# A change to a kernel

A Trainium2 kernel in raw Bass. Each change is traced through the code before it is run; then its result is given, and at the end why.

## The inputs

From the reference program:

~~~python
D_MODEL = 1024
BATCH = 1
SEQ = 512
DEPTH = 1
CTX_LEN = 256
GRID_W = 64
N_HEADS = 16
N_KV_HEADS = 4
GROUP = N_HEADS // N_KV_HEADS
HEAD_DIM = D_MODEL // N_HEADS
ATTN_WIDTH = N_HEADS * HEAD_DIM
KV_WIDTH = N_KV_HEADS * HEAD_DIM
WINDOW = 128
Q_BLOCK = 128
ROPE_BASE = 10000.0
CONV_WIDTH = D_MODEL
CONV_SIZE = 3
N_EXPERTS = 16
EXPERT_FF = D_MODEL
CAPACITY_FACTOR = 2
N_MOD = 6
IN_WIDTH = ATTN_WIDTH + 2 * KV_WIDTH + 3 * CONV_WIDTH + 2 * D_MODEL
EPS = 1e-6
NEG_INF = -1e30
GMLP_WIDTH = 768
GMLP_GROUPS = 4
GMLP_GROUP_DIM = GMLP_WIDTH // GMLP_GROUPS
GMLP_CHUNK = 128
HEAD_DIM_2 = 64
HEADS_PER_GROUP = 4
DILATED_GROUPS = ((128, 1), (512, 4), (2048, 16))
N_ATTN_GROUPS = 3
N_ATTN_HEADS = N_ATTN_GROUPS * HEADS_PER_GROUP
ATTN_WIDTH_2 = N_ATTN_HEADS * HEAD_DIM_2
ATTN_OUT_WIDTH = HEADS_PER_GROUP * HEAD_DIM_2
ATTN_BLOCK = 128
ROPE_THETA = 500000.0
ROT_DIM = HEAD_DIM_2 // 4
N_BRANCHES = 2
D_FF = 2816
CONV_WIDTH_2 = 3
_drawn_inputs = setup_inputs
def setup_inputs(seed=0):
    out = dict(first_inputs(seed))
    for name, value in second_inputs(seed + 1).items():
        if name != "x":
            out[name + "_2"] = value
    return out
def setup_inputs(seed=0):
    import zlib
    import numpy as np
    out = dict(_drawn_inputs(seed))
    spreads = {}
    factors = {'ctx': 3.696,
     'norm1_g': 5.212,
     'attn_sink': 8.0,
     'norm2_g': 6.415,
     'mix_norm_g_2': 4.801,
     'gmlp_norm_g_2': 8.0,
     'ffn_norm_g_2': 11.121,
     'conv_b_2': 31.946,
     'final_norm_g_2': 8.07}
    for name, (base, spread) in spreads.items():
        noise = np.random.default_rng([zlib.crc32(name.encode()), seed]).standard_normal(out[name].shape)
        drawn = base * np.exp(spread * noise) if base else spread * noise
        out[name] = jnp.asarray(drawn.astype(out[name].dtype))
    for name, factor in factors.items():
        out[name] = (out[name] * factor).astype(out[name].dtype)
    return out
~~~

## The kernel

This version passes the check below. Parts that the changes do not touch are left out, as marked.

~~~python
from contextlib import ExitStack
import numpy as np
import concourse.bass as bass
from concourse import mybir
P = 128
T = 512
D = 1024
L = 256
NE = 16
CAP = 64
FF = 2816
F32 = mybir.dt.float32
F32R = mybir.dt.float32r
BF16 = mybir.dt.bfloat16
I32 = mybir.dt.int32
ALU = mybir.AluOpType
ACT = mybir.ActivationFunctionType
AX = mybir.AxisListType
TWO_PI_INV = 0.15915494309189535
MAGIC = 12582912.0
C_COS, C_SIN, C_IOTA, C_FREQ, C_SIGN, C_ID = 0, 512, 1024, 1088, 1089, 1090
C_END = C_ID + 128
M_PREV, M_NEXT, M_ID = 0, 128, 256
# ... lines 24 to 26 left out
def two_pi_parts():
    parts, rest = [], 2.0 * np.pi
    for shift in (9, 21, 33):
        p = np.floor(rest * 2.0**shift) / 2.0**shift
        parts.append(float(p))
        rest -= p
    parts.append(float(np.float32(rest)))
    return parts
class Queues:
    def __init__(self, nc, ctx):
        self.nc = nc
        self.eng = {"pe": nc.tensor, "act": nc.scalar, "dve": nc.vector, "pool": nc.gpsimd, "sp": nc.sync}
        self.items = {k: [] for k in self.eng}
        self.sem = {k: ctx.enter_context(nc.semaphore(f"s_{k}")) for k in ("pe", "act", "dve", "pool")}
        self.count = {k: 0 for k in self.sem}
        self.seen = {k: {} for k in self.eng}
        self.ctx = ctx
        self.n_sems = 0
    def wait(self, e, tokens):
        for t in tokens:
            if t is None:
                continue
            if isinstance(t, list):
                self.wait(e, t)
                continue
            name, sem, value = t
            if self.seen[e].get(name, 0) >= value:
                continue
            self.seen[e][name] = value
            self.items[e].append(lambda sem=sem, value=value, e=e: self.eng[e].wait_ge(sem, value))
    def op(self, e, fn, *tokens, inc=True):
        self.wait(e, tokens)
        if inc:
            self.count[e] += 1
            sem = self.sem[e]
            self.items[e].append(lambda: fn(self.eng[e]).then_inc(sem, 1))
            return (e, sem, self.count[e])
        self.items[e].append(lambda: fn(self.eng[e]))
        return None
    def new_sem(self, name):
        return [name, self.ctx.enter_context(self.nc.semaphore(name)), 0]
    def dma(self, e, out, in_, s, *tokens):
        self.wait(e, tokens)
        s[2] += 16
        value, sem = s[2], s[1]
        self.items[e].append(lambda: self.eng[e].dma_start(out, in_).then_inc(sem, 16))
        return (s[0], sem, value)
    def load(self, out, in_, token):
        self.items["sp"].append(lambda: self.eng["sp"].dma_start(out, in_).then_inc(token[1], 16))
    def emit(self, e):
        for f in self.items[e]:
            f()
def build(nc, a, out):
    with ExitStack() as top:
        q = Queues(nc, top)
        sc = ExitStack()
        def sb(name, cols, dt=F32, stack=top, parts=P):
            return stack.enter_context(nc.sbuf_tensor(name, [parts, cols], dt))
        ps = top.enter_context(nc.psum_tensor("ps", [P, 8 * 512], F32))
        def bank(b, lo=0, hi=512):
            return ps[:, b * 512 + lo:b * 512 + hi]
        free = {b: None for b in range(8)}
        def mm(o, l, r, start, stop, *tokens, inc=False):
            return q.op("pe", lambda e: e.matmul(o, l, r, start=start, stop=stop, skip_group_check=True),
                        *tokens, inc=inc)
        def tr(o, i, ident, *tokens, inc=False):
            return q.op("pe", lambda e: e.transpose(o, i, ident), *tokens, inc=inc)
        def act(o, i, f, *tokens, bias=None, scale=None, accum=None):
            kw = {}
            if bias is not None:
                kw["bias"] = bias
            if scale is not None:
                kw["scale"] = scale
            if accum is not None:
                kw["accum_out"] = accum
            return q.op("act", lambda e: e.activation(o, i, f, **kw), *tokens)
        def tt(o, x, y, op, *tokens, e="dve"):
            return q.op(e, lambda g: g.tensor_tensor(o, x, y, op), *tokens)
        def ts(o, x, s1, s2, op0, op1, *tokens, e="dve"):
            return q.op(e, lambda g: g.tensor_scalar(o, x, s1, s2, op0, op1), *tokens)
        def ts1(o, x, s1, op0, *tokens, e="dve"):
            return q.op(e, lambda g: g.tensor_scalar(o, x, s1, None, op0), *tokens)
        def stt(o, x, s, y, op0, op1, *tokens):
            return q.op("dve", lambda g: g.scalar_tensor_tensor(o, x, s, y, op0, op1), *tokens)
        def cp(o, x, *tokens, e="dve"):
            return q.op(e, lambda g: g.tensor_copy(o, x), *tokens)
        NS = 4
        ring = [sb(f"ring{i}", 2048) for i in range(NS)]
        slot_sems = [q.new_sem(f"slot{i}") for i in range(NS)]
        slots = [(ring[i], slot_sems[i]) for i in range(NS)]
        slabs = []
        class Slab:
            def __init__(self, src, nk, cols, slot, after):
                self.src, self.nk, self.cols, self.slot = src, nk, cols, slot
                self.after = after
                sem = slot[1]
                sem[2] += 16
                self.token = (sem[0], sem[1], sem[2])
                self.raw = slot[0][:, 0:nk * cols].rearrange("p (k n) -> p k n", n=cols)
                self.released = None
                self.split = None
                self.steps = prepare_steps(self)
        def slab(src, nk, cols, pool=None, after=None):
            use = pool or slots
            s = Slab(src, nk, cols, use[slab.n % len(use)], after)
            slab.n += 1
            last = slab.last.get(s.slot[1][0])
            s.prev = last
            slab.last[s.slot[1][0]] = s
            slabs.append(s)
            return s
        slab.n = 0
        slab.last = {}
        def rows(w, k0, nk, c0, nc_):
            return w[k0 * P:(k0 + nk) * P, c0:c0 + nc_].rearrange("(k p) n -> p k n", p=P)
        wsp = []
        wfree = [None, None]
        state = {"nsplit": 0}
        def prepare(s):
            for _ in s.steps:
                pass
# ... lines 148 to 164 left out
        def advance():
            soon[:] = [g for g in soon if next(g, soon) is not soon]
        def ahead(s):
            prepare(s)
            k = plan.index(s)
            if k + 1 < len(plan) and slabs.index(plan[k + 1]) <= slabs.index(s) + 3:
                prepare(plan[k + 1])
        lb = {"banks": [0, 1], "n": 0}
        def next_bank():
            b = lb["banks"][lb["n"] % len(lb["banks"])]
            lb["n"] += 1
            return b
        late = []
        def flush():
            run = late[:]
            late.clear()
            for f in run:
                f()
        def lin_t(*args):
            for _ in lin_steps(*args):
                pass
        def lin_wide(s, hh, hl, N, evac, *tokens):
            ahead(s)
            nm = s.cols // P
# ... lines 189 to 201 left out
            for m in range(nm):
                free[bs[m]] = evac(m, bank(bs[m], 0, N), done[m - nm])
        def lin_steps(parts, hh, hl, N, evac, *tokens):
            nm = parts[0].cols // P
            tot = sum(s.nk for s in parts)
# ... lines 207 to 210 left out
            for n, s in enumerate(parts):
# ... lines 212 to 232 left out
                base += s.nk
        def lin_units(s, hh, hl, N, evac, *tokens):
            prepare(s)
            hi, lo, tok, i = s.split
# ... lines 237 to 240 left out
            for m in range(s.cols // P):
# ... lines 242 to 244 left out
                for k in range(s.nk):
# ... lines 246 to 253 left out
                    if k % 2:
                        advance()
                        if near and s not in early and m == 0 and k == 1:
                            soon.append(plan[n].steps)
                        yield
        def lin_n(s, hh, hl, toks, evac, *tokens):
            ahead(s)
            hi, lo, tok, i = s.split
            for n, cols in enumerate(toks):
                b = next_bank()
                o = bank(b, 0, s.cols)
                for k in range(s.nk):
                    w = (free[b], tok) if k == 0 else ()
                    g = [t[k] if isinstance(t, dict) else t for t in tokens]
                    mm(o, hh[:, k, cols], hi[:, k, :], k == 0, False, *w, *g)
                    mm(o, hl[:, k, cols], hi[:, k, :], False, False)
                    t = mm(o, hh[:, k, cols], lo[:, k, :], False, k == s.nk - 1, inc=k == s.nk - 1)
                free[b] = evac(n, o, t)
            wfree[i] = t
        cst = sb("cst", C_END)
        vrow = sb("vrow", 128)
# ... lines 275 to 278 left out
        sink = sb("sink", 16)
        ones = sb("ones", 128)
        onesrow = sb("onesrow", 512)
        epst = sb("epst", 1)
        halfpi = sb("halfpi", 1)
        cT = sb("cT", 16)
        modT = sb("modT", 96)
        gA1 = sb("gA1", 8)
        gAc = sb("gAc", 8)
        gA2 = sb("gA2", 8)
        mrow = sb("mrow", 256, parts=2)
        small = sb("small", 192)
        tb = sb("tb", 1540)
        state["tb"] = None
        X = sb("X", 4096)
        x_d = nc.dram_tensor("x_spill", (P, 4096), F32, kind="Internal").ap()
        s_sp = q.new_sem("s_sp")
        Xv = X[:, :].rearrange("p (c t) -> p c t", t=T)
        s_cst = q.new_sem("s_cst")
        s_id = q.new_sem("s_id")
        s_snk = q.new_sem("s_snk")
        s_vec = q.new_sem("s_vec")
        s_vec2 = q.new_sem("s_vec2")
        s_x = q.new_sem("s_x")
        s_ctx = q.new_sem("s_ctx")
        s_mask = q.new_sem("s_mask")
        s_out = q.new_sem("s_out")
        ident = cst[:, C_ID:C_ID + 128]
        sc1 = ExitStack()
        wsp[:] = [[sb(f"wsp{i}{h}", 2048, F32R, sc1) for h in "hl"] for i in range(2)]
        H = sb("H", 8192, F32R, sc1)
        M = sb("M", 4096, F32, sc1)
        A = sb("A", 4096, F32, sc1)
        KR = sb("KR", 8192, F32R, sc1)
        V = sb("V", 1536, F32, sc1)
        tb2 = sb("tb2", 1024, F32, sc1)
        tbr = sb("tbr", 512, F32R, sc1)
        mk = sb("mk", M_END1, BF16, sc1)
        Hh = H[:, 0:4096].rearrange("p (c t) -> p c t", t=T)
        Hl = H[:, 4096:8192].rearrange("p (c t) -> p c t", t=T)
        def vec_rows(s, dst, *vs):
            r = 0
            t = None
            for v in vs:
                n = v.shape[0]
                t = q.dma("act", dst[r:r + n, :], v, s)
                r += n
            return t
        def r128(v):
            return v.rearrange("(a p) -> a p", p=P)
        t_vec = vec_rows(s_vec, vrow, r128(a["c"][0]), r128(a["c_ctx"]), r128(a["b_mod"][0]), r128(a["norm1_g"][0]),
                         r128(a["norm2_g"][0]), r128(a["final_norm_g"]),
                         a["conv_w"][0].rearrange("k (a p) -> (k a) p", p=P))
        t_id = q.dma("act", ident, a["const_a"][:, C_ID:C_ID + 128], s_id)
        ctok = A[:, 2048:4096].rearrange("p (a d) -> p a d", d=D)
        xtok = M[:, :].rearrange("p (a d) -> p a d", d=D)
        t_ctx = q.dma("act", ctok, a["ctx"][0].rearrange("(a p) d -> p a d", p=P), s_ctx)
        t_x = q.dma("act", xtok, a["x"][0].rearrange("(a p) d -> p a d", p=P), s_x)
        t_vec2 = vec_rows(s_vec2, vrow2, r128(a["mix_norm_g_2"][0]), r128(a["ffn_norm_g_2"][0]),
                          r128(a["final_norm_g_2"]),
                          a["conv_w_2"][0].rearrange("k (a p) -> (k a) p", p=P), r128(a["conv_b_2"][0]))
        t_cst = q.dma("act", cst[:, 0:C_ID], a["const_a"][:, 0:C_ID], s_cst)
        t_sink = q.dma("act", sink[:, :],
                       a["attn_sink"].rearrange("o g j -> o (g j)").to_broadcast([P, 16]), s_snk)
        t_mask = q.dma("pool", mk[:, :], a["const_b"], s_mask)
        t_ones = q.op("pool", lambda e: e.memset(ones[:, :], 1.0 / D))
        t_eps = q.op("pool", lambda e: e.memset(epst[:, :], 1e-6))
        t_onesrow = q.op("pool", lambda e: e.memset(onesrow[:, :], 1.0))
        t = tr(bank(0, 0, 112), vrow[0:112, :], ident[0:112, 0:112], t_id, t_vec, inc=True)
        t_vt1 = cp(vt1[:, :], bank(0, 0, 112), t)
        free[0] = t_vt1
        bmod = vt1[:, 16:64]
        n1g, n2g, fng = vt1[:, 64:72], vt1[:, 72:80], vt1[:, 80:88]
        cw = vt1[:, 88:112]
        cTv = cT[:, :].rearrange("p (k w) -> p k w", w=2)
# ... lines 354 to 356 left out
        def mod_slab(s, n):
# ... lines 358 to 367 left out
            for h in range(2):
                c = 2 * n + h
                t = ts1(modv[:, c, :], bank(b, 256 + 2 * h, 258 + 2 * h), bmod[:, c:c + 1], ALU.add, t2)
            free[b] = t
            return t
# ... lines 373 to 383 left out
            def pe():
                for h in range(2):
                    t2 = mm(bank(5, 256 + h, 257 + h), o[:, h * P:(h + 1) * P], onesrow[:, 0:1], True, True, t,
                            free[5], t_onesrow, inc=h == 1)
                state[("acc2", i)] = t2
                state["mod"] = tt(modv[:, 2 * n:2 * n + 2, 0], bank(5, 256, 258), bmod[:, 2 * n:2 * n + 2], ALU.add,
                                  t2, free[5])
                free[5] = [state["mod"], free[5]] if free[5] else state["mod"]
            sums.append(pe)
        def to_t(src, ntile, dst, t_in):
            for c in range(8):
                b = next_bank()
                for i in range(ntile):
                    t = tr(bank(b, i * P, (i + 1) * P), src[:, i, c * P:(c + 1) * P], ident,
                           *((free[b], t_in, t_id) if i == 0 else ()), inc=i == ntile - 1)
                if c % 2:
                    t = cp(dst[:, c, :], bank(b, 0, ntile * P), t)
                else:
                    t = act(dst[:, c, :], bank(b, 0, ntile * P), ACT.Copy, t)
                t_dst[c] = free[b] = t
        class Norm:
            def __init__(self, b, acc, N=T, weights=None, bufs=None, e="dve", after=None):
                self.b, self.N, self.g, self.n, self.e = b, N, weights, 0, e
                self.acc = acc
                self.bufs = bufs or [tb[:, 0:512], tb[:, 512:1024]]
                after = after or state["tb"]
                self.tok = {0: after, 1: after}
                self.sum = after
            def add(self, c, x, *tokens):
                i = self.n % 2
                o = self.acc if self.n == 0 else self.bufs[i][:, 0:self.N]
                sc_ = None if self.g is None else self.g[:, c:c + 1]
                t = act(o, x, ACT.Square, *tokens, self.sum if self.n == 0 else self.tok[i], scale=sc_)
                self.square, self.squared = o, t
                if self.n:
                    t = self.tok[i] = tt(self.acc, self.acc, o, ALU.add, t, self.sum, e=self.e)
                self.sum = t
                self.n += 1
            def mean(self):
                self.last = mm(bank(self.b, 0, self.N), ones[:, :], self.acc, True, True, self.sum, t_ones,
                               free[self.b], inc=True)
                return self.last
            def root(self, rs, mean=True):
                if mean:
                    self.mean()
                t = act(rs, bank(self.b, 0, self.N), ACT.Sqrt, self.last, t_eps, bias=epst[:, :])
                free[self.b] = t
                self.done = q.op("dve", lambda e: e.reciprocal(rs, rs), t)
                self.rs = rs
        def apply(norm, src, gA, evac, *tokens, dst=None):
            N = norm.N
            last = {0: norm.tok[0], 1: norm.tok[1]}
            for c in range(8):
                o = dst[:, c, :] if dst is not None else tb[:, (c % 2) * 512:(c % 2) * 512 + N]
                t = stt(o, src[:, c, 0:N], gA[:, c:c + 1], norm.rs, ALU.mult, ALU.mult, norm.done, *tokens,
                        last[c % 2])
                state["apply"] = t
                last[c % 2] = evac(c, o, t)
            state["tb"] = [last[0], last[1]]
        def split_to(hh, hl, done, gB=None, after=None):
            def f(c, o, t):
                N = o.shape[-1]
                if gB is not None:
                    t = act(o, o, ACT.Identity, t, bias=gB[:, c:c + 1])
                t1 = act(hh[:, c, 0:N], o, ACT.Copy, t, after)
                t2 = tt(hl[:, c, 0:N], o, hh[:, c, 0:N].bitcast(F32), ALU.subtract, t, t1, after, e="pool")
                done[c] = t2
                return t2
            return f
        w_mod, w_in = a["w_mod"][0], a["w_in"][0]
        s_mod = [slab(rows(w_mod, 0, 8, 256 * n, 256), 8, 256) for n in range(8)]
        def sp_slab(w, k0, nk, c0, ncols=256):
            s = slab(rows(w, k0, nk, c0, ncols), nk, ncols)
            plan.append(s)
            return s
# ... lines 459 to 461 left out
        def q_slab(g, m):
            s_q[g, m] = sp_slab(w_in, 0, 8, 256 * g + P * m, P)
        def mod2_slab():
            n = 8 + len(s_mod2)
            s_mod2.append(slab(rows(w_mod, 0, 8, 256 * n, 256), 8, 256))
# ... lines 467 to 506 left out
        free[5] = t_vt2
# ... lines 508 to 512 left out
        nctx.tok = nx.tok
# ... lines 514 to 519 left out
        Q = KR[:, 6144:8192].rearrange("p (i t) -> p i t", t=T)
        Vx = V[:, 0:1024].rearrange("p (a n) -> p a n", n=256)
        Vc = V[:, 1024:1536].rearrange("p (a n) -> p a n", n=256)
        def twice(src, hi, lo, m, N, t):
            tr_ = tbr[:, 0:N]
            t0 = act(tr_, src, ACT.Copy, t, state.get("tbr"))
            for par in range(2):
                g = 2 * m + par
                r = slice(64 * par, 64 * par + 64)
                for half in (slice(0, 64), slice(64, 128)):
                    t1 = act(hi[half, g, :], src[r, :], ACT.Copy, t)
                    t2 = tt(lo[half, g, :], src[r, :], tr_[r, :].bitcast(F32), ALU.subtract, t0)
            state["tbr"] = t2
            return [t1, t2]
        t_kc = []
        def ev_ck(m, o, t):
            s = tb[:, 0:L]
            t = act(s, o, ACT.Copy, t, state["tb"])
            state["tb"] = twice(s, KCh, KCl, m, L, t)
            t_kc.append(state["tb"])
            return t
        lin_wide(s_ck, Hh, Hl, L, ev_ck, t_ch)
        def ev_cv(n, o, t):
            return cp(Vc[:, n, :], o, t)
# ... lines 544 to 547 left out
        nx.tok = {0: state["tb"], 1: state["tb"]}
        apply(nx, Xv, gA1, split_to(Hh, Hl, t_h, sh1, after=t_ctx_done), t_gA)
# ... lines 550 to 553 left out
        def rope(o, t, cos, sin, mask, after):
            u, w = tb2[:, 0:512], tb2[:, 512:1024]
            t1 = q.op("dve", lambda e: e.stream_shuffle(w, o, mask), t, after)
            t2 = tt(u, o, cos, ALU.mult, t, t_cst, after)
            t3 = tt(w, w, sin, ALU.mult, t1, t_cst, e="pool")
            t4 = tt(u, u, w, ALU.add, t2, t3, e="pool")
            return u, t4, t2
        t_kx = []
        def ev_k(m, o, t):
            u, t4, t2 = rope(o, t, cosT, sinT, half_turn, state.get("tb2"))
            state["tb2"] = twice(u, Kh, Kl, m, T, t4)
            t_kx.append(state["tb2"])
            return t2
# ... lines 567 to 580 left out
        def scores(g, b, jj, t_q):
            lo_, hi_ = max(0, b - 1) * P, min(4, b + 2) * P
            W = hi_ - lo_
# ... lines 584 to 621 left out
        def normalise(job):
            g, b, jj, pn, lo_, nch, t_pn = job
            base, W, pb = 8 * pn, nch * P, pbuf[pn]
            for i in range(2):
                su, es = sm[:, 32 + base + i:33 + base + i], sm[:, 48 + base + i:49 + base + i]
                t = tt(su, su, es, ALU.add, t_pn[i])
                t = q.op("dve", lambda e, su=su: e.reciprocal(su, su), t)
                t_pn[i] = ts1(pb[:, i, 0:W + 256], pb[:, i, 0:W + 256], su, ALU.mult, t, e="dve")
# ... lines 630 to 673 left out
            def ev_u(m, o, t):
                t_u[m] = act(us[:, m, :], o, ACT.Copy, t, t_tb0, prev.get(("z", m)))
                return t_u[m]
            def ev_c(m, o, t):
                c = 2 * g + m
                y = yf[:, c, :]
                t1 = tt(z[:, 1:513], o, us[:, m, :], ALU.mult, t, t_u[m], t_z0, zst["free"])
                prev[("z", m)] = t1
                t = ts1(y, z[:, 0:512], cw[:, c:c + 1], ALU.mult, t1, t_spill)
                t = stt(y, z[:, 1:513], cw[:, 8 + c:9 + c], y, ALU.mult, ALU.add, t)
                t = stt(y, z[:, 2:514], cw[:, 16 + c:17 + c], y, ALU.mult, ALU.add, t)
                prev[("s", m)] = zst["free"] = t
                return t1
            def ev_b(m, o, t):
                c = 2 * g + m
                t_y[c] = tt(yf[:, c, :], yf[:, c, :], o, ALU.mult, t, prev[("s", m)])
                return t_y[c]
# ... lines 691 to 719 left out
        def mods():
            for n in range(16):
                yield from mod_late(s_mod2[n], 8 + n)
        def fills():
            mod_steps, n = mods(), 0
            for g in range(4):
                for _ in between(g):
                    if n % 2 == 0:
                        next(mod_steps, None)
                    n += 1
                    yield
            for _ in mod_steps:
                pass
# ... lines 733 to 776 left out
        Mv = M[:, :].rearrange("p (c t) -> p c t", t=T)
        def gate_pair(sl, hh, hl, toks, put, Hh=Hh, Hl=Hl, hook=None):
            for n in range(len(sl)):
                t_g = {}
                def ev_g(m, o, t):
                    t_g[m] = act(sg[:, m, :], o, ACT.Sigmoid, t, state.get("tb"), prev.get(("sg", m)))
                    return t_g[m]
                def ev_p(m, o, t):
                    t, prev[("sg", m)] = put(2 * n + m, o, sg[:, m, :], t, t_g[m])
                    return t
# ... lines 787 to 791 left out
        def put_first(c, o, s, t, tg):
            t_m[c] = tt(Mv[:, c, :], o, s, ALU.mult, t, tg, t_conv)
            return t_m[c], t_m[c]
# ... lines 795 to 804 left out
        def split_m(c):
            t1 = act(Hh[:, c, :], Mv[:, c, :], ACT.Copy, state["h_done"], t_m[c])
            t_mh[c] = tt(Hl[:, c, :], Mv[:, c, :], Hh[:, c, :].bitcast(F32), ALU.subtract, t1)
        posi = A[:, 2048:2560].bitcast(I32)
        s_pos = q.new_sem("s_pos")
        t_pos = q.dma("act", posi, a["positions_2"].to_broadcast([P, T]), s_pos, t_o[7])
        cos2, sin2 = cst[:, C_COS:C_COS + 512], cst[:, C_SIN:C_SIN + 512]
        ang, tn, nh, nl = (A[:, 512 * i:512 * i + 512] for i in range(4))
        def trig():
            t = cp(ang, posi, t_pos, t_o[7])
            t = ts1(ang, ang, cst[:, C_FREQ:C_FREQ + 1], ALU.mult, t, t_cst)
            yield
            t = ts1(tn, ang, TWO_PI_INV, ALU.mult, t)
            yield
            t = ts1(tn, tn, MAGIC, ALU.add, t)
            yield
            t = ts1(tn, tn, MAGIC, ALU.subtract, t)
            yield
            t = ts(nh, tn, 1.0 / 2048, MAGIC, ALU.mult, ALU.add, t)
            yield
            t = ts(nh, nh, MAGIC, 2048.0, ALU.subtract, ALU.mult, t)
            yield
            t = tt(nl, tn, nh, ALU.subtract, t)
            yield
            for cpart in two_pi_parts():
                for nn in (nh, nl):
                    t = stt(ang, nn, -cpart, ang, ALU.mult, ALU.add, t)
                    yield
            t = ts(ang, ang, float(np.float32(3.1415925)), float(np.float32(-3.1415925)), ALU.min, ALU.max, t)
            yield
            t1 = act(tn, ang, ACT.Abs, t)
            t1 = ts(tn, tn, -1.0, float(np.pi / 2), ALU.mult, ALU.add, t1)
            t = act(sin2, ang, ACT.Sin, t1, state["tb2"])
            t_cs = act(cos2, tn, ACT.Sin, t1, state["tb2"])
            t_sn = ts1(sin2, sin2, cst[:, C_SIGN:C_SIGN + 1], ALU.mult, t_cs)
            angles["t"] = [t_cs, t_sn]
        angles = {}
        trig_steps = trig()
        def put_second(c, o, s, t, tg):
            t = tt(s, o, s, ALU.mult, t, tg)
            for _ in range(4):
                next(trig_steps, None)
            t_m[c] = tt(Mv[:, c, :], Mv[:, c, :], s, ALU.add, t)
            if c > 5:
                split_m(c)
            return t, t_m[c]
        def last_gate():
            state["h_done"] = wfree[s_ga[3][0].split[3]]
            for c in range(6):
                split_m(c)
        gate_pair(s_ga, yh, yl, t_o, put_second, hook=last_gate)
        state["tb"] = [t_m[6], t_m[7]]
        for _ in trig_steps:
            pass
        t_cs, t_sn = angles["t"]
        t_ga = wfree[s_ga[3][1].split[3]]
        sc1.close()
        sc2 = ExitStack()
        XE = sb("XE", 4096, F32, sc2)
        G = sb("G", 2048, F32R, sc2)
        hs = sb("hs", 1024, F32, sc2)
        hT = sb("hT", 1024, F32, sc2)
        Y = sb("Y", 2048, F32, sc2)
        gr = sb("gr", 512, F32, sc2)
        GT = sb("GT", 1024, F32, sc2)
        rth = sb("rth", 512, F32R, sc2)
        rx = [(sb(f"rx{i}", 2048, F32, sc2), q.new_sem(f"slotx{i}")) for i in range(6)]
        HT = sb("HT", 8192, F32R, sc2)
        rx.append((sb("rx6", 2048, F32, sc2), q.new_sem("slotx6")))
        rtl = sb("rtl", 512, F32R, sc2)
        wr = sb("wr", 128, F32, sc2)
        wrg = sb("wrg", 128, F32, sc2)
        af = sb("af", 64, F32, sc2)
        slt = sb("slt", 64, F32, sc2)
        last_p1 = []
        aft_v = [t_att, state["tb2"], state["tbr"], state["scores"]]
        aft_a = [t_sn, t_cs, t_o[7]]
        aft_m = [t_mh[c] for c in range(8)]
        wg, wu, wd = a["w_exp_gate"][0], a["w_exp_up"][0], a["w_exp_down"][0]
        turns = [(rx[6], aft_v), (rx[4], aft_a), (rx[5], aft_a), (rx[2], aft_m), (rx[3], aft_m)]
        first = slab.n
        turns += [(slots[(first + i) % NS], None) for i in range(NS)] + [(rx[0], last_p1), (rx[1], last_p1)]
        s_exp = {}
        xn = {"n": 0}
        def xslab(w, k0):
            slot, after = turns[xn["n"] % len(turns)]
            xn["n"] += 1
            return slab(rows(w, k0, 2, 0, 1024), 2, 1024, pool=[slot], after=after)
        for pr in range(8):
            for e in (2 * pr, 2 * pr + 1):
                s_exp[e, "g"] = [xslab(wg[e], 2 * k) for k in range(4)]
                s_exp[e, "u"] = [xslab(wu[e], 2 * k) for k in range(4)]
            for k in range(4):
                for e in (2 * pr, 2 * pr + 1):
                    s_exp.setdefault((e, "d"), []).append(xslab(wd[e], 2 * k))
        s_wr = q.new_sem("s_wr")
        t_wr = q.dma("act", wr[:, :].rearrange("p (k e) -> p k e", e=16),
                     a["w_router"][0].rearrange("(k p) e -> p k e", p=P), s_wr, aft_v)
        wrv = wr[:, :].rearrange("p (k e) -> p k e", e=16)
        wrgv = wrg[:, :].rearrange("p (k e) -> p k e", e=16)
        t_wrg = tt(wrgv, wrv, gA2[:, :].unsqueeze(2).to_broadcast([P, 8, 16]), ALU.mult, t_wr, t_gA2, aft_v)
        for k in range(8):
            t = mm(ps[0:16, 5 * 512:5 * 512 + 1], wrv[:, k, :], sh2[:, k:k + 1], k == 0, k == 7, t_wr, t_mod,
                   free[5], inc=k == 7)
        lbias = small[0:16, 96:97]
        t_lb = free[5] = cp(lbias, ps[0:16, 5 * 512:5 * 512 + 1], t)
        t_X = {}
        n2 = Norm(7, tb[:, 1024:1536])
        htv = [HT[:, 0:4096].rearrange("p (i d) -> p i d", d=D), HT[:, 4096:8192].rearrange("p (i d) -> p i d", d=D)]
        lb["banks"] = [0, 1, 2, 3]
        rt = {}
        def turn_x(c):
            b = 4 + c % 2
            for i in range(4):
                t = tr(bank(b, i * P, (i + 1) * P), Xv[:, c, i * P:(i + 1) * P], ident, t_X[c], free[b], inc=i == 3)
            v = bank(b).rearrange("p (i d) -> p i d", d=P)
            hi, lo = (h[:, :, c * P:(c + 1) * P] for h in htv)
            t0 = act(hi, v, ACT.Copy, t, t_ga)
            rt["ht"] = free[b] = tt(lo, v, hi.bitcast(F32), ALU.subtract, t0, t_ga)
            rt["lg"] = mm(ps[0:16, 6 * 512:7 * 512], wrgv[:, c, :], Xv[:, c, :], c == 0, c == 7, t_wrg,
                          free[6], inc=c == 7)
        for n in range(4):
            def ev_o(m, o, t):
                c = 2 * n + m
                t_X[c] = stt(Xv[:, c, :], o, g1c[:, c:c + 1], Xv[:, c, :], ALU.mult, ALU.add, t, t_reload)
                n2.add(c, Xv[:, c, :], t_X[c])
                late.append(lambda: turn_x(c))
                return t_X[c]
            lin_t([s_wo[n]], Hh, Hl, T, ev_o, t_mh)
        t_p1 = wfree[s_wo[3].split[3]]
        last_p1.append(t_p1)
        n2.mean()
        flush()
        rs = tb[:, 1024:1536]
        n2.root(rs, mean=False)
        t_ht = rt["ht"]
        lgT = Y[0:16, 0:512]
        t = tt(lgT, ps[0:16, 6 * 512:7 * 512], rs[0:16, :], ALU.mult, rt["lg"], n2.done, last_p1)
        free[6] = t
        t = ts1(lgT, lgT, lbias, ALU.add, t, t_lb)
# ... lines 945 to 952 left out
        free[b] = t
# ... lines 954 to 967 left out
        free[6] = t
# ... lines 969 to 975 left out
        t_slo = tt(slo, slo, sel, ALU.mult, t)
# ... lines 977 to 981 left out
        free[6] = t_slt
# ... lines 983 to 986 left out
        t_xe, t_e, t_Gf = {}, {}, {}
        t_R = {0: [t2]}
        def onehot(o, e0, ne, *tokens):
            return tt(o, iota.unsqueeze(1).unsqueeze(1).to_broadcast([P, 4, ne, 64]),
                      slt3[:, :, e0:e0 + ne].unsqueeze(3).to_broadcast([P, 4, ne, 64]), ALU.is_equal, t_slt, *tokens)
# ... lines 992 to 1019 left out
        def gate_rows(pr):
            g4 = gr[:, :].rearrange("p (i e j) -> p i e j", e=2, j=64)
            t0 = onehot(g4, 2 * pr, 2, gr_st["free"])
            t0 = tt(g4, g4, af3[:, :, 2 * pr:2 * pr + 2].unsqueeze(3).to_broadcast([P, 4, 2, 64]), ALU.mult, t0)
            def pe():
                for i in range(4):
                    t = tr(bank(7, i * P, (i + 1) * P), gr[:, i * P:(i + 1) * P], ident, t0, free[7], inc=i == 3)
                gr_st["free"] = t
                gated[pr] = free[7] = cp(GT[:, (pr % 2) * 512:(pr % 2) * 512 + 512], bank(7), t, last_p1,
                                         gr_st.get(pr - 2))
            return pe
# ... lines 1031 to 1035 left out
        hs_free, hT_free, sil_free = [last_p1, last_p1], [last_p1, last_p1], [state["tb"], state["tb"]]
        Y_free = [last_p1, last_p1]
        t_Y = {}
        def expert(e):
# ... lines 1040 to 1050 left out
            t_e[e] = t
            t1 = act(sil[n], bank(n), ACT.Silu, res["g"], sil_free[n])
            free[n] = t1
            t2 = tt(hsv[n], bank(2 + n), sil[n], ALU.mult, t1, res["u"], hs_free[n])
            free[2 + n] = t2
            sil_free[n] = t2
            return t2
        def turn(e, t2):
            n = e % 2
            for c in range(4):
                t = tr(bank(4, c * P, (c + 1) * P), hsv[n][:, c * P:(c + 1) * P], ident, t2, free[4], inc=c == 3)
            hs_free[n] = t
            t = cp(hT[:, n * 512:(n + 1) * 512], bank(4), t, hT_free[n])
            free[4] = t
            return t
        def down(pr, toks):
            for k in range(8):
                for dh in range(2):
                    for n in range(2):
                        s = s_exp[2 * pr + n, "d"][k // 2]
                        t = mm(bank(5 + dh)[64 * n:64 * n + 64, :], hTv[n][:, k % 4, k // 4, :],
                               s.raw[:, k % 2, dh * 512:(dh + 1) * 512], k == 0, k == 7,
                               s.token, toks[n], free[5 + dh],
                               inc=(k % 2 == 1 and dh == 1) or k == 7)
                        s.released = t
            hT_free[0] = hT_free[1] = t
            n = pr % 2
            t1 = cp(Yv[n][:, 0:512], bank(5), t, Y_free[n])
            free[5] = t1
            t2 = act(Yv[n][:, 512:1024], bank(6), ACT.Copy, t, Y_free[n])
            free[6] = t2
            t_Y[pr] = [t1, t2]
        t_X2 = {}
        def combine(pr, bs=(7,), hook=None):
            for c in range(8):
                b = bs[c % len(bs)]
                t = mm(bank(b), Yv[pr % 2][:, c * P:(c + 1) * P], GT[:, (pr % 2) * 512:(pr % 2) * 512 + 512], True, True,
                       t_Y[pr], gated[pr], free[b],
                       inc=True)
                free[b] = t_X2[c] = stt(Xv[:, c, :], bank(b), g2c[:, c:c + 1], Xv[:, c, :], ALU.mult, ALU.add, t)
                flush()
                if hook:
                    hook(c)
            Y_free[pr % 2] = gr_st[pr] = t
        for pr in range(8):
            ta = expert(2 * pr)
            gates = gate_rows(pr)
            if pr:
                combine(pr - 1)
            tA = turn(2 * pr, ta)
            if pr in (1, 2, 4):
                lb["banks"] = [1, 3, 5, 6]
                gather({1: 1, 2: 2, 4: 3}[pr])
            tb_ = expert(2 * pr + 1)
            gates()
            tB = turn(2 * pr + 1, tb_)
            down(pr, [tA, tB])
        state["tb"] = [sil_free[0], sil_free[1]]
        nf = Norm(0, tb[:, 1024:1536], e="pool")
        wacc = onesrow[:, :]
        fsq = small[:, 112:120]
        t_fsq = tt(fsq, fng, fng, ALU.mult)
        wsum = [t_slo, t_fsq]
        t_Xr = {}
        def squares(c):
            nf.add(c, Xv[:, c, :], t_X2[c])
            if c:
                wsum[:] = [stt(wacc, nf.square, fsq[:, c:c + 1], wacc, ALU.mult, ALU.add, nf.squared, wsum[:])]
            else:
                wsum[:] = [ts1(wacc, nf.square, fsq[:, c:c + 1], ALU.mult, nf.squared, wsum[:])]
            nf.sum = nf.tok[c % 2] = [nf.sum, wsum[0]]
            t_Xr[c] = nf.squared
        combine(7, (7, 4, 2, 3), squares)
        t_p2 = Y_free[1]
        state["tb"] = [nf.tok[0], nf.tok[1]]
        rs1, rs2 = tb[:, 1024:1536], onesrow[:, :]
        t_wm = mm(bank(1), ones[:, :], wacc, True, True, wsum, t_ones, free[1], inc=True)
        nf.mean()
        v = hs[:, 0:512]
        t = ts(v, bank(0), 1e-6, 1e-12, ALU.mult, ALU.add, nf.last, hs_free[0], hs_free[1])
        free[0] = t
        t = free[1] = tt(rs2, v, bank(1), ALU.add, t, t_wm)
        t = act(rs2, rs2, ACT.Sqrt, t)
        t_rs2 = q.op("dve", lambda e: e.reciprocal(rs2, rs2), t)
        nf.root(rs1, mean=False)
        t_rs1 = nf.done
        p2 = [t_p2, t_X2[7], nf.last, t_rs2]
        sc2.close()
        last_slot = {}
        sc3 = ExitStack()
        H = sb("H2", 8192, F32R, sc3)
        Hh = H[:, 0:4096].rearrange("p (c t) -> p c t", t=T)
        Hl = H[:, 4096:8192].rearrange("p (c t) -> p c t", t=T)
        w_in2 = a["w_in_2"][0]
        wsp[:] = [[sb(f"wsq{i}{h}", 2048, F32R, sc3) for h in "hl"] for i in range(2)]
        wfree[:] = [p2, p2]
        def sp3(w, k0, nk, c0, ncols=256):
            s = slab(rows(w, k0, nk, c0, ncols), nk, ncols, pool=slots)
            plan.append(s)
            return s
        s_u = [sp3(w_in2, 0, 8, 256 * n) for n in range(3)]
        s_va = [sp3(w_in2, 0, 8, 768 + 256 * n) for n in range(3)]
        s_g0 = [(sp3(w_in2, 0, 8, 3840 + 256 * n), sp3(a["w_branch_a_2"][0], 0, 6, 256 * n)) for n in range(4)]
        s_v2 = [sp3(w_in2, 0, 8, 3072 + 256 * n) for n in range(3)]
        s_qk2, s_g1 = [], []
        for jj in range(2):
            s_qk2.append([[sp3(w_in2, 0, 8, o + 256 * g + 128 * jj, 128) for o in (1536, 2304)] for g in range(3)])
            early.extend(s for pair in s_qk2[jj] for s in pair)
            s_g1 += [sp3(w_in2, 0, 8, 4864 + 256 * n) for n in (2 * jj, 2 * jj + 1)]
        s_bb = sp3(a["w_branch_b_2"][0], 0, 2, 0, 1024)
        s_wo2 = [sp3(a["w_out_2"][0], 0, 8, 256 * n) for n in range(4)]
        s_up, s_dn = [], []
        wup, wdn = a["w_up_2"][0], a["w_down_2"][0]
        for half in range(2):
            o0 = 1408 * half
            ups = []
            for n in range(6):
                w = 256 if n < 5 else 128
                ups.append((sp3(wup, 0, 8, o0 + 256 * n, w), sp3(wup, 0, 8, FF + o0 + 256 * n, w)))
            s_up.append(ups)
            s_dn.append([(sp3(wdn, 11 * half, 6, 256 * n), sp3(wdn, 11 * half + 6, 5, 256 * n)) for n in range(4)])
        lb["banks"] = [0, 1, 2, 3, 4, 5, 6, 7]
        gg = gA1
        t_gg = tt(gg[:, :], fng, mixg, ALU.mult, t_rs2)
        t_h = {}
        nf.rs, nf.done = rs2, t_rs2
        prepare(s_u[0])
        prepare(s_u[1])
        apply(nf, Xv, gg, split_to(Hh, Hl, t_h, after=p2), t_gg)
        t_N = {}
        for c in range(8):
            t_N[c] = stt(Xv[:, c, :], Xv[:, c, :], fng[:, c:c + 1], rs1, ALU.mult, ALU.mult, state["apply"], t_Xr[c],
                          t_rs1)
        state["tb"].append(t_N[7])
        scm = ExitStack()
        M2 = sb("M2", 4096, F32, scm)
        Mv = M2[:, :].rearrange("p (c t) -> p c t", t=T)
        scy = ExitStack()
        yah = sb("yah", 3072, F32R, scy)
        yal = sb("yal", 3072, F32R, scy)
        yahv = yah[:, :].rearrange("p (c t) -> p c t", t=T)
        yalv = yal[:, :].rearrange("p (c t) -> p c t", t=T)
        scg = ExitStack()
        ug = sb("ug", 3072, F32, scg)
        vg = sb("vg", 3072, F32, scg)
        gb = sb("gb", 768, F32, scg)
        ws = sb("ws", 512, F32, scg)
        wsT = sb("wsT", 512, F32, scg)
        bs = sb("bs", 512, F32, scg)
        s_g = q.new_sem("s_g")
        t_gl = q.dma("act", gb[:, :], a["gmlp_norm_g_2"].to_broadcast([P, 768]), s_g, p2)
        t_gl = q.dma("act", ws[:, :].rearrange("p (g s) -> p g s", s=P), a["w_spatial_2"][0].rearrange("g t s -> t g s"), s_g)
        t_gl = q.dma("act", bs[:, :], a["b_spatial_2"].rearrange("o g t -> o (g t)").to_broadcast([P, 512]), s_g)
        t_ws = []
        for g in range(4):
            t_ws.append(q.op("pool", lambda e, g=g: e.affine_select(
                out=ws[:, g * P:(g + 1) * P], in_=ws[:, g * P:(g + 1) * P], compare_op=ALU.is_ge, fill=0.0,
                base=0, pattern=[[-1, 128]], channel_multiplier=1), t_gl))
# ... lines 1209 to 1211 left out
        for n in range(3):
            def ev_gu(m, o, t):
                c = 2 * n + m
                t_u[c] = act(ugv[:, c, :], o, ACT.Gelu, t, p2)
                return t_u[c]
            if n:
                lin_t([s_u[n]], Hh, Hl, T, ev_gu, t_h)
            else:
                lin_wide(s_u[n], Hh, Hl, T, ev_gu, t_h)
        b = next_bank()
        for g in range(4):
            t = tr(bank(b, g * P, (g + 1) * P), ws[:, g * P:(g + 1) * P], ident, t_ws[g], free[b], inc=g == 3)
        t_wsT = cp(wsT[:, :], bank(b), t, p2)
        free[b] = t_wsT
        t_v = {}
        for n in range(3):
            def ev_gv(i, o, t):
                t_v[i] = act(vgv[:, i, 256 * n:256 * n + 256], o, ACT.Gelu, t, p2)
                return t_v[i]
# ... lines 1231 to 1266 left out
        def put_a(c, o, s, t, tg):
            t_m[c] = tt(Mv[:, c, :], o, s, ALU.mult, t, tg, p2)
            return t_m[c], t_m[c]
# ... lines 1270 to 1273 left out
        m2_d = nc.dram_tensor("m2_spill", (P, 4096), F32, kind="Internal").ap()
# ... lines 1275 to 1300 left out
        def rope2(o, t):
            w, u = tb[:, 0:512], tb[:, 512:1024]
            t1 = q.op("dve", lambda e: e.stream_shuffle(w, o, turn8), t, ropes["tb"], t_gm)
            t2 = tt(u, o, cos2, ALU.mult, t, ropes["tb"], t_cs)
            t3 = tt(w, w, sin2, ALU.mult, t1, t_sn, e="pool")
            t4 = tt(u, u, w, ALU.add, t2, t3, e="pool")
            return u, t4, t2
# ... lines 1308 to 1359 left out
        def scores2(r, jj):
# ... lines 1361 to 1376 left out
            S_ = [ps[:, 1024:1792], ps[:, 1792:2560]]
# ... lines 1378 to 1389 left out
        def normalise2(r, t_pn):
            for i in range(2):
                n = 6 * (r % 2) + i
                su = small[:, 100 + n:101 + n]
                t = q.op("dve", lambda e, su=su: e.reciprocal(su, su), t_pn[i])
                t_pn[i] = ts1(ppv[r % 2][:, i, :], ppv[r % 2][:, i, :], su, ALU.mult, t)
            return t_pn
# ... lines 1397 to 1423 left out
        def gates1():
            for n in range(4):
                def ev(m, o, t):
                    c = 2 * n + m
                    t_sg1[c] = act(sg1[:, c, :], o, ACT.Sigmoid, t, t_xs)
                    return t_sg1[c]
                yield from lin_units(s_g1[n], Hh, Hl, T, ev)
# ... lines 1431 to 1477 left out
        MH = sb("MH", 8192, F32R, scm)
# ... lines 1479 to 1482 left out
        def put_b(c, o, t):
            s_ = sg1[:, c, :]
            t0 = tt(s_, o, s_, ALU.mult, t, t_sg1[c])
            t = tt(s_, Mv[:, c, :], s_, ALU.add, t0, t_mr)
            t1 = act(mh[:, c, :], s_, ACT.Copy, t, p3)
            t_mh[c] = tt(ml[:, c, :], s_, mh[:, c, :].bitcast(F32), ALU.subtract, t1, p3, e="pool")
            return t0
# ... lines 1490 to 1496 left out
            def ev_o2(m, o, t):
                c = 2 * n + m
                t_X3[c] = tt(Xv[:, c, :], o, Xv[:, c, :], ALU.add, t, t_reload)
                n3.add(c, Xv[:, c, :], t_X3[c])
                return t_X3[c]
# ... lines 1502 to 1508 left out
        apply(n3, Xv, ffng, split_to(Hh, Hl, t_h3, after=t_ga), t_X3[7])
# ... lines 1510 to 1525 left out
                def ev_a(m, o, t):
                    c = 11 * half + 2 * n + m
                    z = av[:, m, :]
                    t0 = act(z[:, 2:514], o, ACT.Copy, t, t_a0, prev.get(("cv", m)), t_wo2)
                    y = acv[:, m, :]
                    t = ts1(y, z[:, 0:512], cw2[:, c:c + 1], ALU.mult, t0, prev.get(("g", m)), t_wo2)
                    t = stt(y, z[:, 1:513], cw2[:, 22 + c:23 + c], y, ALU.mult, ALU.add, t)
                    t = stt(y, z[:, 2:514], cw2[:, 44 + c:45 + c], y, ALU.mult, ALU.add, t)
                    prev[("cv", m)] = t
                    prev[("a", m)] = act(y, y, ACT.Gelu, t, bias=cb2[:, c:c + 1])
                    return t0
                def ev_v(m, o, t):
                    c = 2 * n + m
                    y = acv[:, m, :]
                    t0 = tt(y, y, o, ALU.mult, t, prev[("a", m)])
                    t1 = act(hfhv[:, c, :], y, ACT.Copy, t0, hf_free)
                    t2 = tt(hflv[:, c, :], y, hfhv[:, c, :].bitcast(F32), ALU.subtract, t1, hf_free)
                    prev[("g", m)] = t2
                    t_hf[c] = t2
                    return t0
# ... lines 1546 to 1549 left out
                def ev_d(m, o, t):
                    c = 2 * n + m
                    t_X3[c] = tt(Xv[:, c, :], o, Xv[:, c, :], ALU.add, t, state["apply"])
                    if half:
                        n4.add(c, Xv[:, c, :], t_X3[c])
                    return t_X3[c]
# ... lines 1556 to 1561 left out
        def ev_last(c, o, t):
            t_F[c] = t
            return t_F[c]
        n4.root(tb[:, 1024:1536])
        apply(n4, Xv, fin2g, ev_last, t_X3[7], n4.sum, dst=Xv)
# ... lines 1567 to 1592 left out
        def _(e):
            q.emit("sp")
        @block.scalar
        def _(e):
            q.emit("act")
        @block.vector
        def _(e):
            q.emit("dve")
        @block.gpsimd
        def _(e):
            q.emit("pool")
        @block.tensor
        def _(e):
            q.emit("pe")
def constants():
# ... lines 1608 to 1616 left out
    a[:, C_COS:C_COS + 512] = np.tile(cos.T, (2, 1))
    a[:, C_SIN:C_SIN + 512] = np.tile((sin * sign).T, (2, 1))
# ... lines 1619 to 1638 left out
def kernel(**inputs):
# ... lines 1640 to 1643 left out
    for name, x in list(inputs.items()) + list(constants().items()):
        x = np.ascontiguousarray(x)
        arrays[f"in_{name}"] = x
        aps[name] = nc.dram_tensor(f"in_{name}", x.shape, mybir.dt.from_np(x.dtype), kind="ExternalInput").ap()
    out = nc.dram_tensor("out_0", (1, T, D), F32, kind="ExternalOutput").ap()
# ... lines 1649 to 1652 left out
~~~

## The check

Each version is built for the chip and then run in the instruction-level simulator with its race detector on. The run must end, and the outputs must be finite and agree with the reference within bounds. A version can fail by a data race, a semaphore race, a deadlock, NaN or inf, wrong values, a read of memory that it has not written, or a refusal by the build. The simulator fills memory that was never written with NaN and refuses most reads of bytes that still belong to an earlier tile.

## Change 1, to the kernel above

~~~diff
--- before.py
+++ after.py
@@ -305,15 +305,15 @@
         s_out = q.new_sem("s_out")
         ident = cst[:, C_ID:C_ID + 128]
         sc1 = ExitStack()
-        wsp[:] = [[sb(f"wsp{i}{h}", 2048, F32R, sc1) for h in "hl"] for i in range(2)]
-        H = sb("H", 8192, F32R, sc1)
+        KR = sb("KR", 8192, F32R, sc1)
         M = sb("M", 4096, F32, sc1)
         A = sb("A", 4096, F32, sc1)
-        KR = sb("KR", 8192, F32R, sc1)
         V = sb("V", 1536, F32, sc1)
         tb2 = sb("tb2", 1024, F32, sc1)
         tbr = sb("tbr", 512, F32R, sc1)
         mk = sb("mk", M_END1, BF16, sc1)
+        wsp[:] = [[sb(f"wsp{i}{h}", 2048, F32R, sc1) for h in "hl"] for i in range(2)]
+        H = sb("H", 8192, F32R, sc1)
         Hh = H[:, 0:4096].rearrange("p (c t) -> p c t", t=T)
         Hl = H[:, 4096:8192].rearrange("p (c t) -> p c t", t=T)
         def vec_rows(s, dst, *vs):
@@ -860,6 +860,14 @@
         t_ga = wfree[s_ga[3][1].split[3]]
         sc1.close()
         sc2 = ExitStack()
+        HT = sb("HT", 8192, F32R, sc2)
+        rx = [(sb(f"rx{i}", 2048, F32, sc2), q.new_sem(f"slotx{i}")) for i in range(5)]
+        rtl = sb("rtl", 512, F32R, sc2)
+        wr = sb("wr", 128, F32, sc2)
+        wrg = sb("wrg", 128, F32, sc2)
+        af = sb("af", 64, F32, sc2)
+        slt = sb("slt", 64, F32, sc2)
+        sb("pad", 320, F32, sc2)
         XE = sb("XE", 4096, F32, sc2)
         G = sb("G", 2048, F32R, sc2)
         hs = sb("hs", 1024, F32, sc2)
@@ -868,22 +876,15 @@
         gr = sb("gr", 512, F32, sc2)
         GT = sb("GT", 1024, F32, sc2)
         rth = sb("rth", 512, F32R, sc2)
-        rx = [(sb(f"rx{i}", 2048, F32, sc2), q.new_sem(f"slotx{i}")) for i in range(6)]
-        HT = sb("HT", 8192, F32R, sc2)
-        rx.append((sb("rx6", 2048, F32, sc2), q.new_sem("slotx6")))
-        rtl = sb("rtl", 512, F32R, sc2)
-        wr = sb("wr", 128, F32, sc2)
-        wrg = sb("wrg", 128, F32, sc2)
-        af = sb("af", 64, F32, sc2)
-        slt = sb("slt", 64, F32, sc2)
+        rx += [(sb(f"rx{i}", 2048, F32, sc2), q.new_sem(f"slotx{i}")) for i in (5, 6)]
         last_p1 = []
         aft_v = [t_att, state["tb2"], state["tbr"], state["scores"]]
         aft_a = [t_sn, t_cs, t_o[7]]
         aft_m = [t_mh[c] for c in range(8)]
         wg, wu, wd = a["w_exp_gate"][0], a["w_exp_up"][0], a["w_exp_down"][0]
-        turns = [(rx[6], aft_v), (rx[4], aft_a), (rx[5], aft_a), (rx[2], aft_m), (rx[3], aft_m)]
+        turns = [(rx[4], aft_v), (rx[2], aft_a), (rx[3], aft_a), (rx[0], aft_m), (rx[1], aft_m)]
         first = slab.n
-        turns += [(slots[(first + i) % NS], None) for i in range(NS)] + [(rx[0], last_p1), (rx[1], last_p1)]
+        turns += [(slots[(first + i) % NS], None) for i in range(NS)] + [(rx[5], last_p1), (rx[6], last_p1)]
         s_exp = {}
         xn = {"n": 0}
         def xslab(w, k0):
@@ -1105,45 +1106,15 @@
             gates()
             tB = turn(2 * pr + 1, tb_)
             down(pr, [tA, tB])
-        state["tb"] = [sil_free[0], sil_free[1]]
-        nf = Norm(0, tb[:, 1024:1536], e="pool")
-        wacc = onesrow[:, :]
-        fsq = small[:, 112:120]
-        t_fsq = tt(fsq, fng, fng, ALU.mult)
-        wsum = [t_slo, t_fsq]
-        t_Xr = {}
-        def squares(c):
-            nf.add(c, Xv[:, c, :], t_X2[c])
-            if c:
-                wsum[:] = [stt(wacc, nf.square, fsq[:, c:c + 1], wacc, ALU.mult, ALU.add, nf.squared, wsum[:])]
-            else:
-                wsum[:] = [ts1(wacc, nf.square, fsq[:, c:c + 1], ALU.mult, nf.squared, wsum[:])]
-            nf.sum = nf.tok[c % 2] = [nf.sum, wsum[0]]
-            t_Xr[c] = nf.squared
-        combine(7, (7, 4, 2, 3), squares)
-        t_p2 = Y_free[1]
-        state["tb"] = [nf.tok[0], nf.tok[1]]
-        rs1, rs2 = tb[:, 1024:1536], onesrow[:, :]
-        t_wm = mm(bank(1), ones[:, :], wacc, True, True, wsum, t_ones, free[1], inc=True)
-        nf.mean()
-        v = hs[:, 0:512]
-        t = ts(v, bank(0), 1e-6, 1e-12, ALU.mult, ALU.add, nf.last, hs_free[0], hs_free[1])
-        free[0] = t
-        t = free[1] = tt(rs2, v, bank(1), ALU.add, t, t_wm)
-        t = act(rs2, rs2, ACT.Sqrt, t)
-        t_rs2 = q.op("dve", lambda e: e.reciprocal(rs2, rs2), t)
-        nf.root(rs1, mean=False)
-        t_rs1 = nf.done
-        p2 = [t_p2, t_X2[7], nf.last, t_rs2]
+        t_d7 = hT_free[0]
         sc2.close()
-        last_slot = {}
         sc3 = ExitStack()
-        H = sb("H2", 8192, F32R, sc3)
         Hh = H[:, 0:4096].rearrange("p (c t) -> p c t", t=T)
         Hl = H[:, 4096:8192].rearrange("p (c t) -> p c t", t=T)
         w_in2 = a["w_in_2"][0]
         wsp[:] = [[sb(f"wsq{i}{h}", 2048, F32R, sc3) for h in "hl"] for i in range(2)]
-        wfree[:] = [p2, p2]
+        wfree[:] = [t_Gf[3], t_Gf[3]]
+        H = sb("H2", 8192, F32R, sc3)
         def sp3(w, k0, nk, c0, ncols=256):
             s = slab(rows(w, k0, nk, c0, ncols), nk, ncols, pool=slots)
             plan.append(s)
@@ -1169,6 +1140,39 @@
                 ups.append((sp3(wup, 0, 8, o0 + 256 * n, w), sp3(wup, 0, 8, FF + o0 + 256 * n, w)))
             s_up.append(ups)
             s_dn.append([(sp3(wdn, 11 * half, 6, 256 * n), sp3(wdn, 11 * half + 6, 5, 256 * n)) for n in range(4)])
+        state["tb"] = [sil_free[0], sil_free[1]]
+        nf = Norm(0, tb[:, 1024:1536], e="pool")
+        wacc = onesrow[:, :]
+        fsq = small[:, 112:120]
+        t_fsq = tt(fsq, fng, fng, ALU.mult)
+        wsum = [t_slo, t_fsq]
+        t_Xr = {}
+        def squares(c):
+            nf.add(c, Xv[:, c, :], t_X2[c])
+            if c:
+                wsum[:] = [stt(wacc, nf.square, fsq[:, c:c + 1], wacc, ALU.mult, ALU.add, nf.squared, wsum[:])]
+            else:
+                wsum[:] = [ts1(wacc, nf.square, fsq[:, c:c + 1], ALU.mult, nf.squared, wsum[:])]
+            nf.sum = nf.tok[c % 2] = [nf.sum, wsum[0]]
+            t_Xr[c] = nf.squared
+        combine(7, (7, 4, 2, 3), squares)
+        t_p2 = Y_free[1]
+        state["tb"] = [nf.tok[0], nf.tok[1]]
+        rs1, rs2 = tb[:, 1024:1536], onesrow[:, :]
+        next(s_u[0].steps)
+        t_wm = mm(bank(1), ones[:, :], wacc, True, True, wsum, t_ones, free[1], inc=True)
+        nf.mean()
+        v = hs[:, 0:512]
+        t = ts(v, bank(0), 1e-6, 1e-12, ALU.mult, ALU.add, nf.last, hs_free[0], hs_free[1])
+        free[0] = t
+        t = free[1] = tt(rs2, v, bank(1), ALU.add, t, t_wm)
+        t = act(rs2, rs2, ACT.Sqrt, t)
+        next(s_u[0].steps)
+        t_rs2 = q.op("dve", lambda e: e.reciprocal(rs2, rs2), t)
+        nf.root(rs1, mean=False)
+        t_rs1 = nf.done
+        p2 = [t_p2, t_X2[7], nf.last, t_rs2]
+        last_slot = {}
         lb["banks"] = [0, 1, 2, 3, 4, 5, 6, 7]
         gg = gA1
         t_gg = tt(gg[:, :], fng, mixg, ALU.mult, t_rs2)
~~~

### Trace

1. The hunks in order.
- H1: reorders the `sc1` allocations to KR, M, A, V, tb2, tbr, mk, wsp (4 tensors), H.
- H2 and H3: reorder `sc2` to HT, rx0–rx4, rtl, wr, wrg, af, slt, pad (320), XE, G, hs, hT, Y, gr, GT, rth, rx5, rx6. The `turns` list is renumbered.
- H4: takes the final-norm block and `combine(7, ...)` away from before `sc2.close()` and adds an unused `t_d7`. The `H = sb("H2", ...)` line moves below the `Hh`/`Hl` lines and below `wsq`. `wfree` becomes `t_Gf[3]` instead of `p2`.
- H5: puts the block back after the slab list and adds two `next(s_u[0].steps)`. It touches banks 0, 1, 2, 3, 4, 7 and `tb`, `onesrow`, `hs`, `Y`, `GT`.

2. Layout of `sc1`, in 4-byte columns from the stack base. The passing `turns` pairs rx2 and rx3 with `aft_m` and rx4 and rx5 with `aft_a`, which fits a stack allocator: old M was at 16384 and old rx2 at 12288+4096 = 16384.
- KR 0–8192, M 8192–12288, A 12288–16384, V 16384–17920.
- tb2 to 18944, tbr to 19456.
- mk starts at 19456. `M_END1` is left out; call its size m columns.
- wsp from 19456+m, H from 27648+m to 35840+m.

3. Layout of `sc2`.
- HT 0–8192, rx0 8192, rx1 10240, rx2 12288, rx3 14336, rx4 16384–18432.
- rtl to 18944, wr to 19072, wrg to 19200, af to 19264, slt to 19328, pad to 19648.
- XE 19648–23744, G to 25792, hs to 26816, hT to 27840.
- Y 27840–29888, gr to 30400, GT to 31424, rth to 31936, rx5 to 33984, rx6 to 36032.
- The total equals that of `sc1` when m = 192, which is 384 bf16 and fits `M_ID` = 256 plus 128. The old `sc2` total was 35712 and the old `sc1` total 36032, so the peak does not grow.

4. Do the `turns` waits match the bytes underneath?
- rx0 and rx1 cover M and wait on `aft_m`.
- rx2 and rx3 cover A and wait on `aft_a`.
- rx4 covers V and the first half of tb2 and waits on `aft_v`.
- rx5 and rx6 lie inside the old H (27840–36032) and wait on `last_p1`, which holds `t_p1`, the last `w_out` matmul reading `Hh`/`Hl`.
- `wr` and `wrg` lie on tbr; `t_wr` and `t_wrg` carry `aft_v`, which includes `state["tbr"]`.
- HT lies on KR as before, with `t_ga` on its writes.
Every pairing is carried over correctly.

5. The middle buffers. XE, G, hs and hT now cover wsp exactly (19648–27840). Y, gr, GT, rth, rx5 and rx6 cover H. Before the change the same two groups sat over wsp (0–8192) and H (8192–16384, including old rx0 and rx1). The relative overlap is unchanged, so `last_p1` on `lgT`, `hs_free`, `hT_free` and `Y_free` guards the same pairs.

6. Layout of `sc3`. wsq takes 0–8192, over HT. H2 takes 8192–16384, over rx0–rx3. Later tensors start at 16384 as before. Is `wfree[:] = [t_Gf[3], t_Gf[3]]` enough for overwriting HT? The lines of `gather` that set `t_Gf` and those of `prepare_steps` are left out, so this stays open. The last printed call is `gather(3)` at `pr` = 4.

7. Which tensor do the second-stage `Hh` and `Hl` name? The new order is:
`sc3 = ExitStack()`
`Hh = H[:, 0:4096].rearrange(...)`
`Hl = H[:, 4096:8192].rearrange(...)`
and only afterwards `H = sb("H2", 8192, F32R, sc3)`.
When the two slices are taken, `H` is still the `sc1` tensor "H", whose stack closed at `sc1.close()`. So `Hh`/`Hl` are the old "H" at 27840–36032, and H2 has no printed user. Before the change the views were of H2.

8. Would the build refuse the closed handle? The passing kernel calls `lin_t([s_wo[n]], Hh, Hl, T, ev_o, t_mh)` after `sc1.close()`, which shows that such a handle lowers. The change also uses `Yv`, `GT` and `hs` after `sc2.close()` in the same way. No refusal follows from the printed lines.

9. First write through the old handle: `apply(nf, Xv, gg, split_to(Hh, Hl, t_h, after=p2), t_gg)`.
- c = 0 writes `Hh` at 27840–28352, inside Y.
- c = 7 writes `Hh` at 31424–31936, rth, and `Hl` at 35520–36032, rx6.
- Both `t1` and `t2` wait on `after=p2`. `t_p2` is the last matmul of `combine(7)`, and the Trainium skill, "PSUM — Partial Sum Buffer", states that matmuls start and complete in program order. That puts `down(7)`'s reads of the rx slots and `combine`'s reads of Y and GT before these writes.
- All eight chunks are written under the name "H" before `lin_wide(s_u[0], Hh, Hl, ...)` reads them through `t_h`.
This first use is ordered and initialised.

10. What does `sc3` place over 27840–36032 afterwards?
- M2 16384–20480, yah to 23552, yal to 26624.
- ug 26624–29696, vg 29696–32768, gb to 33536, ws to 34048, wsT to 34560, bs to 35072.
- `Hh` chunks 0–3 (27840–29888) overlap ug from its column 1216 and the first 192 columns of vg. Chunks 4–7 overlap vg.
- `Hl` (31936–36032) has chunk c at 31936+512c. Chunk 1 (32448–32960) meets gb, chunks 2–3 meet gb and ws, chunk 4 meets ws and wsT, chunks 5–6 meet wsT and bs.
Live activations and the gMLP buffers now share bytes.

11. Is anything ordering those writers?
- The write is `t_gl = q.dma("act", gb[:, :], ..., s_g, p2)`; the `ws` and `bs` DMAs follow with no further token.
- They sit on the "act" queue behind the `Hh` copies of `split_to`.
- `Hl` is written on Pool: `t2 = tt(hl[:, c, 0:N], ..., e="pool")`.
- The ScalarE queue does learn of some Pool ticks indirectly: the `stt` for c waits `last[c % 2]`, the Pool write of c−2, and the copy for c waits that `stt`. The copy at c = 7 thus follows Pool's c = 5.
- Issue of a DMA behind that copy is not its completion, but the copy's wait was passed at issue, which covers chunks up to 5.
- Chunk 6 (35008–35520) overlaps bs in 35008–35072, and nothing on the "act" queue waits for `t_h[6]` or `t_h[7]` before the `bs` DMA. That is two unordered writes.

12. The readers. The matmuls of `lin_wide(s_u[0], Hh, Hl, T, ev_gu, t_h)` read `Hl` chunks 1–6 after `t_h[k]` only. They never wait on `s_g`, and the three DMAs never wait on them. The Trainium skill, "DMA: Bandwidth & Descriptors", gives the completion semaphore as the only sign that data has landed. The DMA writes to gb, ws and bs are therefore unordered against the PE reads on every schedule. If a DMA lands first, the matmul reads bytes that belong to gb, ws or bs.

13. Remaining places.
- `ev_gu` writes `ugv[:, 2, :]` (27648–28160) over `Hh` chunk 0 while later slabs still need it, which gives wrong values or a foreign-bytes read, later than step 12.
- The moved block keeps its waits: `hs_free`, `free[1]`, `wsum`, `t_ones`.
- `hs` at 25792 is clear of wsq, so `v` survives the early `next(s_u[0].steps)`.
- The length of the `steps` generator is left out.

14. Weighing. The stale `Hh`/`Hl` views certainly collide with live `sc3` tensors. The first collision is the `gb`/`ws`/`bs` DMAs against Pool's write of `Hl` chunk 6 and the PE's reads of `Hl`, with no semaphore between them. A refused read of bytes owned by gb, ws or bs ranks second. Wrong values rank last. The forecast is a data race.

Verdict before the run: it fails with a data race (chance of passing: 3 in 100).

### Result

The version failed with a data race.

~~~text
RaceCondition: Single-core race (core 0)
WRITE(gb) without proper synchronization with prior op READ(H) which is PE instruction #4354, but this WRITE is only synchronized with PE instructions through #4343. The current op is SDMA packets on HWDGE queue of Activation (qActDynamicHW) engines 0,1,2,3,4,5,6,7,8,9,10,11,12,13,14,15 (#21 on engine 0).
Prior Instruction I-11077 :  PE Matmult out=[dt.float32@ps_set+3584:[[4096, 128], [1, 512]]] in=[dt.float32r@H_set+4608:[[8192, 128], [1, 512]], dt.float32r@wsq0h_set+384:[[2048, 128], [1, 128]]] start_tensor_calc=False stop_tensor_calc=False tile_size=(128, 128) tile_position=(0, 0) 
Current Instruction I-1834 : ACT DMACopy out=[dt.float32@gb_set:[[768, 128], [1, 768]]] in=[dt.float32@in_gmlp_norm_g_2_set:[[0, 128], [1, 768]]] queue=qActDynamicHW mode=Copy oob_is_err=True cce_op=AluOpType.bypass single_packet=False ant_dge_precooked=True  update:S[s_g]+=16
~~~

## Trying a fix

Steps 7 and 12 found it: `H_set+4608` is stale `Hl` chunk 1, columns 32448–32960, overlapping `gb` at 32768. PE #4354 reads it; the DMA knows PE only through #4343. `Hh` and `Hl` must be sliced from H2 after its allocation, keeping wsq first.

~~~diff
--- before.py
+++ after.py
@@ -1110,10 +1110,10 @@
         sc2.close()
         sc3 = ExitStack()
-        Hh = H[:, 0:4096].rearrange("p (c t) -> p c t", t=T)
-        Hl = H[:, 4096:8192].rearrange("p (c t) -> p c t", t=T)
         w_in2 = a["w_in_2"][0]
         wsp[:] = [[sb(f"wsq{i}{h}", 2048, F32R, sc3) for h in "hl"] for i in range(2)]
         wfree[:] = [t_Gf[3], t_Gf[3]]
         H = sb("H2", 8192, F32R, sc3)
+        Hh = H[:, 0:4096].rearrange("p (c t) -> p c t", t=T)
+        Hl = H[:, 4096:8192].rearrange("p (c t) -> p c t", t=T)
         def sp3(w, k0, nk, c0, ncols=256):
             s = slab(rows(w, k0, nk, c0, ncols), nk, ncols, pool=slots)
~~~

The views now name H2 at 8192–16384, apart from `gb`, `ws`, `bs`, `ug` and `vg`, all above 26624. Their first writes wait for `p2`, which follows the last reads of rx0–rx3 in `down(7)`. No allocation moves, so the space total stays. The remaining risk is `wfree` holding only `t_Gf[3]` for writes of wsq over HT, since its lines in `gather` are left out; `t_Gf[3]` is likely the last matmul that reads HT. A pass is likely. Chance of passing: 88 in 100.

The patched version passed the check.

The pass confirms that the `gb` conflict is gone and that no other fault was hidden behind it under this check; the patched version was not run on a chip. The patch cures the fault: it adds no wait and gives up nothing of the change, neither the new layouts nor the early `next(s_u[0].steps)`. No run tested `wfree[:] = [t_Gf[3], t_Gf[3]]` alone, and the try's reading of `t_Gf[3]` guesses at left-out lines of `gather`.

## Why change 1 failed

The deciding rule is the message's: a write must be synchronized with an earlier read of the same bytes. The aliasing comes from the code, since Python binds a slice where it stands. Before the change the H2 line came first, so the views named bytes that `sc3` owned.

A chip can be harmed too: no semaphore keeps the DMA into `gb` from replacing `Hl` bytes that later slabs still read (not run).

The trace in hindsight. Step 7 found the stale binding; steps 10 and 12 placed `gb` on `Hl` chunk 1 and named the reported pair.

Step 3 inferred the 192 columns of `mk`; the reported overlap agrees with it. Step 12 ("after `t_h[k]` only") rested on left-out lines of `lin_wide`, and step 13 on the left-out `ugv` definition. The run stopped at `gb`, so step 11's pair (`bs` against Pool's write of chunk 6) was not reported. Step 8 is confirmed: the closed handle built. Step 6's doubt about `wfree[:] = [t_Gf[3], t_Gf[3]]` concerns a line that stands unchanged in the patched version, where the detector raised nothing; that settles nothing about the chip.

To carry over. When a change reorders allocations and a Python name is reused for a new tensor, check which tensor each slice of that name binds at its own line. If it is the released one, lay out the later allocations over its range. An access there that nothing orders with an access through the old slice is a race when either of them writes, and even an ordered write spoils data that the old slice must still supply.
